# A change to a kernel

A Trainium2 kernel in Tile. Each change is traced through the code before it is run; then its result is given, and at the end why.

## The inputs

From the reference program:

~~~python
D_MODEL = 2048
BATCH = 1
SEQ = 256
DEPTH = 1
CHUNK = 64
M_WIDTH = D_MODEL // 2
R_WIDTH = D_MODEL - M_WIDTH
M_HEADS = 4
M_HEAD_DIM = M_WIDTH // M_HEADS
R_BLOCKS = 8
R_BLOCK_DIM = R_WIDTH // R_BLOCKS
CONV_WIDTH = 4
LRU_C = 8.0
N_GROUPS = 4
EXPERTS_PER_GROUP = 8
N_EXPERTS = N_GROUPS * EXPERTS_PER_GROUP
TOP_K = 2
D_EXPERT = D_MODEL // 4
MOE_BLOCK = 128
EPS = 1e-6
IN_SPLITS = [M_WIDTH, M_WIDTH, M_WIDTH, M_WIDTH, M_HEADS, M_HEADS, R_WIDTH, R_WIDTH]
IN_WIDTH = sum(IN_SPLITS)
kernel_name = 'hybrid_mlstm_rglru_hmoe_block'
_first_inputs = setup_inputs
_narrow_inputs = setup_inputs
~~~

The reference program's inputs, by name, type and shape:

~~~text
x: float32 [1, 256, 2048]
c: float32 [1, 2048]
w_ada: float32 [1, 2048, 12288]
b_ada: float32 [1, 12288]
w_in: float32 [1, 2048, 6152]
b_gates: float32 [1, 8]
conv_qk: float32 [1, 4, 2048]
mh_norm_g: float32 [1, 1024]
lru_conv_w: float32 [1, 4, 1024]
lru_conv_b: float32 [1, 1024]
w_lru_a: float32 [1, 8, 128, 128]
b_lru_a: float32 [1, 1024]
w_lru_x: float32 [1, 8, 128, 128]
b_lru_x: float32 [1, 1024]
lru_lambda: float32 [1, 1024]
lru_norm_g: float32 [1, 1024]
w_out: float32 [1, 2048, 2048]
w_group: float32 [1, 2048, 4]
b_group: float32 [1, 4]
w_router: float32 [1, 2048, 32]
b_router: float32 [1, 32]
w_e_gate: float32 [1, 32, 2048, 512]
w_e_up: float32 [1, 32, 2048, 512]
w_e_down: float32 [1, 32, 512, 2048]
final_g: float32 [2048]
~~~

## The kernel

This version passes the check below.

~~~python
from collections import deque
import numpy as np
import concourse.bass as bass
import concourse.tile as tile
from concourse import mybir
from concourse.bass import ds
from concourse._compat import with_exitstack
F32 = mybir.dt.float32
F32R = mybir.dt.float32r
I32 = mybir.dt.int32
AF = mybir.ActivationFunctionType
OP = mybir.AluOpType
AX = mybir.AxisListType
D = 2048
S = 256
NE = 32
FE = 512
EPS = 1e-6
ROUNDS = [[(30, 2), (31, 2)]]
ROUNDS += [[(0, 3), (15, 1)], [(7, 2), (14, 2)], [(1, 3), (16, 1)], [(2, 3), (17, 1)], [(8, 2), (13, 2)],
           [(3, 3), (18, 1)], [(4, 3), (19, 1)], [(9, 2), (12, 2)], [(5, 3), (20, 1)], [(10, 2), (11, 2)],
           [(22, 1), (23, 1), (24, 1), (25, 1)], [(6, 3), (21, 1)]]
LAST = [26, 27, 28, 29]
OVER = [30, 31, 0, 1, 2, 3, 4]
NR = len(ROUNDS)
NB = 1 + 2 * len(OVER)
OVER_AFTER = 2
F1 = 3
MIDS = (5640,)
EARLY = (2,)
THR = 53
ORDER = [(n + i, kk) for n in (0, 2) for kk in range(4) for i in range(2)]
ON_DVE = {2: (), 4: (1, 3), 3: (1, 3), 5: ()}
PREFETCH = 4
C_ID, C_SEL, C_LT, C_ONE, C_MASK, C_IOTA, C_SLOT = 0, 128, 176, 304, 432, 688, 817
C_E32 = C_SLOT + NR
C_KEY = C_E32 + 32
C_P = C_KEY + 64
C_TAB = C_P + 1
C_R8 = C_TAB + 384
C_RB = C_R8 + 8
C_KC = C_RB + NR
C_B0 = C_KC + 2
NCONST = C_B0 + 2
def constants():
    c = np.zeros((128, NCONST), np.float32)
    p = np.arange(128)
    c[:, C_ID:C_ID + 128] = np.eye(128)
    c[:, C_LT:C_LT + 128] = p[:, None] < p[None, :]
    c[:, C_ONE:C_ONE + 128] = 1.0
    for m in range(8):
        c[m::32, C_SEL + m] = 1.0
    c[:, C_SEL + 11] = 1.0
    c[:, C_MASK:C_MASK + 256] = np.where(np.arange(256)[None, :] >= p[:, None], 0.0, -1e30)
    c[:, C_IOTA:C_IOTA + 129] = np.arange(129)[None, :]
    c[:, C_SLOT:C_SLOT + NR] = p[:, None] + 128 * np.arange(NR)[None, :]
    e = np.arange(32)
    c[:, C_E32:C_E32 + 32] = e
    mul = np.where(e < 2, 0.0, 32.0)
    add = np.where(e < 2, -1.0 - e, 31.0 - e)
    c[:, C_KEY:C_KEY + 32] = mul
    c[:, C_KEY + 32:C_KEY + 64] = add
    c[:32, C_KC] = mul
    c[:32, C_KC + 1] = add
    c[:, C_P] = p
    base, cap, osh = np.zeros(32), np.zeros(32), np.zeros(32)
    for r, members in enumerate(ROUNDS):
        col = 0
        for rank, tiles in members:
            base[rank], cap[rank] = 128 * r + 32 * col, 32 * tiles
            col += tiles
        assert col == 4
    for i, rank in enumerate(LAST):
        base[rank], cap[rank] = 128 * NR + 32 * i, 32
    for i, rank in enumerate(OVER):
        osh[rank] = 128 * NR + 128 + 256 * i - cap[rank] - base[rank]
    for i, t in enumerate((base, cap, osh)):
        c[:32, C_TAB + 128 * i:C_TAB + 128 * i + 128] = t[:, None]
    c[:, C_B0:C_B0 + 2] = 1 + base[30:32]
    c[:, C_R8:C_R8 + 8] = 8 - np.arange(8)
    c[:, C_RB:C_RB + NR] = 128 * np.arange(NR)
    return c
@with_exitstack
def block_kernel(ctx, tc, x, c, w_ada, b_ada, w_in, b_gates, vec_a, vec_b, w_lru_a, w_lru_x, w_out,
                 w_rt, b_rt, w_e_gate, w_e_up, w_e_down, const, out):
    nc = tc.nc
    V, A, G, PE, SP = nc.vector, nc.scalar, nc.gpsimd, nc.tensor, nc.sync
    sb = ctx.enter_context(tc.tile_pool(name="sb", bufs=1))
    psum = ctx.enter_context(tc.tile_pool(name="psum", bufs=1, space=bass.MemoryType.PSUM))
    ctx.enter_context(tc.manual_schedule(engines={mybir.EngineType.SP, mybir.EngineType.PE}))
    def pa(shape=(128, 512), name="pa"):
        return psum.tile(list(shape), F32, name=name, tag="a", bufs=6)
    def pb(shape=(128, 512), name="pb"):
        return psum.tile(list(shape), F32, name=name, tag="b", bufs=2)
    def w2(shape, name, dt=F32):
        return sb.tile(list(shape), dt, name=name, tag="w2", bufs=8)
    def st(shape, name, tag=None, bufs=1, dt=F32):
        return sb.tile(list(shape), dt, name=name, tag=tag or name, bufs=bufs)
    def small(shape, name):
        return st([128] + shape, name)
    def tcopy(o, i):
        V.tensor_copy(o, i)
    side = deque()
    sums = deque()
    def step():
        for q in (sums, side):
            if q:
                g = q.popleft()
                if next(g, "end") != "end":
                    q.append(g)
    def drain():
        while side or sums:
            step()
    ring = deque(st([128, 4, 512], f"ring{i}") for i in range(8))
    def chunk(src, cond=None):
        t = ring[0]
        ring.rotate(-1)
        if cond is None:
            SP.dma_start(t, src)
        else:
            SP.dma_start(t, src, cond=cond)
        return t
    cs = st([128, NCONST], "cs")
    c_sb = st([128, 16], "c_sb")
    X = st([128, 2, D], "X", "S1")
    SP.dma_start(c_sb, c.rearrange("(p k) -> p k", k=16))
    ident = cs[:, C_ID:C_ID + 128]
    ones = cs[:, C_ONE:C_ONE + 128]
    va = w2([128, 128], "va")
    vb = w2([32, 128], "vb")
    bg = st([128, 8], "bg")
    brt = st([128, 36], "brt")
    wg = st([128, 16, 8], "wg")
    wlru = st([128, 2, 8, 128], "wlru", "V8")
    wr = st([128, 16, 36], "wr")
    arow = {}
    def ada_start(sec):
        b = st([128, 512], "brow", bufs=2)
        V.memset(b, 0.0)
        A.dma_start(b[0:4, :], b_ada[sec * D:sec * D + D].rearrange("(a n) -> a n", a=4))
        arow[sec] = b
    A.dma_start(cs[:, :C_LT], const[:, :C_LT])
    ada_start(1)
    ada_start(0)
    A.dma_start(va, vec_a)
    A.dma_start(vb, vec_b)
    A.dma_start(bg, b_gates.to_broadcast([128, 8]))
    A.dma_start(brt, b_rt.to_broadcast([128, 36]))
    epsc = st([128, 2], "epsc")
    V.memset(epsc[:, 0:1], EPS)
    V.memset(epsc[:, 1:2], 1e-30)
    eps = epsc[:, 0:1]
    th = st([128, 16], "th16")
    A.activation(th, c_sb, AF.Tanh, scale=0.5)
    V.scalar_tensor_tensor(th, th, 1.0, c_sb, op0=OP.add, op1=OP.mult)
    cz = st([128, 16, 36], "cz")
    V.memset(cz, 0.0)
    V.tensor_scalar(cz[:, :, 3], th, 0.5, None, op0=OP.mult)
    oz = cs[:, C_SEL + 8:C_SEL + 44]
    ada = st([128, 6, 16], "ada")
    adx = st([128, 2, 16], "adx")
    def ada_w(sec, n, kk):
        col = sec * D + n * 512
        return chunk(w_ada[:, col:col + 512].rearrange("(p k) n -> p k n", k=16)[:, kk * 4:kk * 4 + 4])
    def ada_now(sec, n, ps):
        for kk in range(4):
            w = ada_w(sec, n, kk)
            for j in range(4):
                PE.matmul(ps[32 * j:32 * j + 32], cz[:, kk * 4 + j, 3 - n:35 - n], w[:, j], start=kk == 0, stop=kk == 3)
            yield
    def ada_quarters(sec, n, ps):
        row = w2([128, 512], "row")
        V.tensor_tensor(row, ps, arow[sec], op=OP.add)
        yield
        pc = pb([128, 4])
        for j in range(4):
            js = slice(j * 128, j * 128 + 128)
            PE.matmul(pc[:, j:j + 1], row[:, js], cs[:, C_SEL + n:C_SEL + n + 1], start=True, stop=True)
        one = 1.0 if sec == 1 else 0.0
        V.tensor_scalar(ada[:, sec, n * 4:n * 4 + 4], pc, one, None, op0=OP.add)
    def ada_sum(sec, n, acc, ps):
        yield
        if acc is not None:
            PE.matmul(ps[0:32], oz[:, 3 - n:35 - n], acc, start=False, stop=True, skip_group_check=True)
        if n < 3:
            return
        row = w2([128, 512], "row")
        V.tensor_tensor(row, ps, arow[sec], op=OP.add)
        yield
        one = 1.0 if sec in (1, 4) else 0.0
        for o, perm in ((ada[:, sec], False),) + (((adx[:, sec - 3], True),) if sec in (3, 4) else ()):
            pc = pb([128, 4, 4])
            for j in range(4):
                PE.matmul(pc[:, :, j], row[:, j::4] if perm else row[:, j * 128:j * 128 + 128],
                          cs[:, C_SEL:C_SEL + 4], start=True, stop=True)
            V.tensor_scalar(o, pc.rearrange("p a b -> p (a b)"), one, None, op0=OP.add)
            yield
    def ada_later():
        for sec in (2, 4, 3, 5):
            ada_start(sec)
            ps = pa()
            accs = {}
            for n, kk in ORDER:
                if kk == 0 and n in ON_DVE[sec]:
                    accs[n] = st([128, 512], "acc", bufs=2)
                acc = accs.get(n)
                w = ada_w(sec, n, kk)
                for j in range(4):
                    k = kk * 4 + j
                    if acc is None:
                        PE.matmul(ps[32 * j:32 * j + 32], cz[:, k, 3 - n:35 - n], w[:, j], start=k < 4 and n == 0,
                                  stop=n == 2 and kk == 3 and 3 in ON_DVE[sec] or n == 3 and kk == 3)
                    elif k == 0:
                        V.tensor_scalar(acc, w[:, j], cz[:, k, 3:4], None, op0=OP.mult)
                    else:
                        V.scalar_tensor_tensor(acc, w[:, j], cz[:, k, 3:4], acc, op0=OP.mult, op1=OP.add)
                if kk == 3 and (acc is not None or n == 3):
                    sums.append(ada_sum(sec, n, acc, ps))
                yield
    later = ada_later()
    def bcast(cols, pool=pb):
        p = pool([128, 4, 128])
        for j in range(4):
            PE.transpose(p[:, j], cols[:, j:j + 1].to_broadcast([128, 128]), ident)
        return p.rearrange("p a b -> p (a b)")
    def rstd_of(ss, n, name):
        r = st(list(ss.shape), name)
        A.activation(r, ss, AF.Sqrt, scale=1.0 / n, bias=eps[:ss.shape[0]])
        V.reciprocal(r, r)
        return r
    ss1 = st([128, 2], "ss1")
    xT = st([128, 16, S], "xT", "S2")
    def load_x():
        for h in range(2):
            SP.dma_start(X[:, h], x[h * 128:(h + 1) * 128])
        for h in range(2):
            A.activation(xT[:, 8 * h:8 * h + 8].rearrange("p a b -> p (a b)"), X[:, h], AF.Square,
                         accum_out=ss1[:, h:h + 1])
        r1 = rstd_of(ss1, D, "r1")
        for h in range(2):
            V.tensor_scalar(X[:, h], X[:, h], r1[:, h:h + 1], None, op0=OP.mult)
    def x_transposed(k0):
        for k in range(k0, k0 + 4, 2):
            p = pb([128, 2, S])
            for i in range(2):
                for h in range(2):
                    PE.transpose(p[:, i, h * 128:h * 128 + 128], X[:, h, (k + i) * 128:(k + i + 1) * 128], ident)
            for i in range(2):
                A.activation(xT[:, k + i], p[:, i], AF.Copy, scale=ada[:, 1, k + i:k + i + 1])
    HH = st([128, 16, S], "HH", "S3", dt=F32R)
    HL = st([128, 16, S], "HL", "S4", dt=F32R)
    def modulate(n):
        for k in range(4 * n, 4 * n + 4):
            A.activation(HH[:, k], xT[:, k], AF.Identity, bias=ada[:, 0, k:k + 1])
            V.scalar_tensor_tensor(HL[:, k], xT[:, k], ada[:, 0, k:k + 1], HH[:, k], op0=OP.add, op1=OP.subtract)
    col = st([128, 160], "col")
    hb = st([128, 3, 8], "hb")
    ls4 = st([128, 2, 8], "ls4")
    msel = st([4, 4, 128], "msel")
    cw_qk = lambda tap, ch: col[:, tap * 16 + ch:tap * 16 + ch + 1]
    cw_r = lambda tap, ch: col[:, 64 + tap * 8 + ch:64 + tap * 8 + ch + 1]
    cb_r = lambda ch: col[:, 96 + ch:97 + ch]
    lng = lambda ch: col[:, 128 + ch:129 + ch]
    def log_sigmoid(o, z, name):
        sh = list(z.shape)
        m, e, w, q = (st(sh, f"{name}{i}") for i in range(4))
        V.tensor_scalar(m, z, -1.0, None, op0=OP.mult)
        V.tensor_tensor(m, z, m, op=OP.min)
        A.activation(e, m, AF.Exp)
        V.tensor_scalar(w, e, 1.0, None, op0=OP.add)
        V.tensor_scalar(q, w, -1.0, None, op0=OP.add)
        V.tensor_tensor(q, e, q, op=OP.subtract)
        V.reciprocal(e, w)
        V.tensor_tensor(q, q, e, op=OP.mult)
        A.activation(w, w, AF.Ln)
        V.tensor_tensor(q, w, q, op=OP.add)
        V.tensor_scalar(m, z, 0.0, None, op0=OP.min)
        V.tensor_tensor(o, m, q, op=OP.subtract)
    def vectors():
        p = pb([128, 160])
        PE.transpose(p[:, :128], va, ident)
        PE.transpose(p[:, 128:160], vb, ident[:32, :32])
        tcopy(col, p)
        V.tensor_scalar(hb[:, 0:2], col[:, 104:120], 0.5, None, op0=OP.mult)
        V.tensor_scalar(hb[:, 2], col[:, 136:144], 0.5, None, op0=OP.mult)
    def decay():
        log_sigmoid(ls4[:, 0], col[:, 120:128], "lsl")
        V.tensor_scalar(ls4[:, 0], ls4[:, 0], 4.0, None, op0=OP.mult)
        V.tensor_scalar(ls4[:, 1], ls4[:, 0], -1.0, None, op0=OP.mult)
        V.tensor_scalar(msel, ident[:4, :4, None].to_broadcast([4, 4, 128]), -1.0, None, op0=OP.mult)
    mx = st([4, S], "mx")
    gcols = st([128, 2, 2, 4], "gcols")
    def gates():
        wz = w2([128, 16, 32], "wz")
        V.memset(wz, 0.0)
        tcopy(wz[:, :, 0:8], wg)
        yield
        z = st([128, 2, 8], "gz")
        p = pb([128, S])
        for k in range(16):
            o = p[32 * (k % 4):32 * (k % 4) + 32]
            PE.matmul(o, wz[:, k], HH[:, k].bitcast(F32), start=k < 4, stop=False)
            PE.matmul(o, wz[:, k], HL[:, k].bitcast(F32), start=False, stop=k >= 12)
        zr = w2([128, S], "zr")
        tcopy(zr, p)
        yield
        p = pb([128, 2, 8])
        for h in range(2):
            PE.matmul(p[:, h], zr[:, h * 128:h * 128 + 128], cs[:, C_SEL:C_SEL + 8], start=True, stop=True)
        V.tensor_tensor(z, p, bg[:, None].to_broadcast([128, 2, 8]), op=OP.add)
        lf = st([128, 2, 4], "lf")
        log_sigmoid(lf, z[:, :, 4:8], "lsf")
        yield
        gl, fa, om = (w2([4, 2, S], n) for n in ("gl", "fa", "om"))
        for i, t in enumerate((z[:, :, 0:4], lf)):
            p = pb([4, S])
            for h in range(2):
                PE.transpose(p[:, h * 128:h * 128 + 128], t[:, h], ident)
            tcopy(gl[:, i], p)
        V.memset(om[:, 0], 1.0)
        V.tensor_tensor_scan(fa[:, 0], om[:, 0], gl[:, 1], 0.0, op0=OP.mult, op1=OP.add)
        V.tensor_tensor(fa[:, 1], gl[:, 0], fa[:, 0], op=OP.subtract)
        V.tensor_tensor_scan(mx, om[:, 0], fa[:, 1], 0.0, op0=OP.mult, op1=OP.max)
        V.tensor_tensor(om[:, 1], fa[:, 0], mx, op=OP.add)
        A.activation(om[:, 1], om[:, 1], AF.Exp, scale=-1.0)
        yield
        p = pb([128, 2, 2, 4])
        for i, q in enumerate((fa, om)):
            for h in range(2):
                PE.transpose(p[:, i, h], q[:, 1, h * 128:h * 128 + 128], ident[:4, :4])
        tcopy(gcols, p)
    def split(s):
        ws = st([128, 2, 512], "ws", bufs=5, dt=F32R)
        A.activation(ws[:, 0], s, AF.Copy)
        V.tensor_tensor(ws[:, 1], s, ws[:, 0], op=OP.subtract)
        return ws[:, 0], ws[:, 1]
    def by_channel(ps, kk, col0, mid=None):
        w = chunk(w_in[kk * 512:kk * 512 + 512, col0:col0 + 512].rearrange("(k p) n -> p k n", p=128))
        for j in range(4):
            if mid and j == 1:
                mid()
            wh, wl = split(w[:, j])
            k = kk * 4 + j
            for ch in range(4):
                o = ps[ch // 2][:, ch % 2]
                cc = slice(ch * 128, ch * 128 + 128)
                PE.matmul(o, wh[:, cc], HH[:, k], start=k == 0 and ch % 2 == 0, stop=False, skip_group_check=True)
                PE.matmul(o, wh[:, cc], HL[:, k], start=False, stop=False, skip_group_check=True)
                PE.matmul(o, wl[:, cc], HH[:, k], start=False, stop=k == 15, skip_group_check=True)
    def by_token(ps, w, AH, AL, ka, first, last, mid=None):
        for j in range(4):
            if mid and j == 2:
                mid()
            wh, wl = split(w[:, j])
            for h in range(2):
                t = slice(h * 128, h * 128 + 128)
                PE.matmul(ps[h], AH[:, ka + j, t], wh, start=first and j == 0, stop=False)
                PE.matmul(ps[h], AL[:, ka + j, t], wh, start=False, stop=False)
                PE.matmul(ps[h], AH[:, ka + j, t], wl, start=False, stop=last and j == 3)
    done = [0]
    def between():
        step()
        done[0] += 1
        for _ in range((done[0] < THR) + (done[0] < 37 and done[0] % 6 == 0)):
            next(later, None)
    def w_in_group(col0, evac):
        ps = [pa([128, 2, S]) for _ in range(2)]
        for kk in range(4):
            by_channel(ps, kk, col0, step if col0 in MIDS else None)
            between()
        for ch in range(4):
            evac(ch, ps[ch // 2][:, ch % 2])
    def conv(o, ps, w, bias):
        if bias is None:
            A.activation(o, ps, AF.Copy, scale=w(3))
        else:
            A.activation(o, ps, AF.Identity, scale=w(3), bias=bias)
        for tap in (2, 1, 0):
            s = 3 - tap
            V.scalar_tensor_tensor(o[:, s:], ps[:, :S - s], w(tap), o[:, s:], op0=OP.mult, op1=OP.add)
    def evac_xr(g):
        def f(ch, ps):
            n = g * 4 + ch
            conv(XR[:, n], ps, lambda tap: cw_r(tap, n), cb_r(n))
        return f
    def evac_gr(g):
        def f(ch, ps):
            n = g * 4 + ch
            t = w2([128, S], "t1")
            u = w2([128, S], "t2")
            A.activation(t, ps, AF.Square, scale=0.044715 ** 0.5)
            V.scalar_tensor_tensor(u, t, 1.0, ps, op0=OP.add, op1=OP.mult)
            A.activation(u, u, AF.Tanh, scale=0.7978845608028654)
            V.scalar_tensor_tensor(GR[:, n], u, 1.0, ps, op0=OP.add, op1=OP.mult)
        return f
    def lru(g):
        for m in range(2):
            ns = (4 * g + 2 * m, 4 * g + 2 * m + 1)
            pz = [pb([128, 2, S]) for _ in range(2)]
            for gi in range(2):
                for i, n in enumerate(ns):
                    PE.matmul(pz[gi][:, i], wlru[:, gi, n], XR[:, n], start=True, stop=True)
            tx, a, tt, a2 = (LT[:, m, i] for i in range(4))
            for i, n in enumerate(ns):
                A.activation(a2[:, i], pz[0][:, i], AF.Tanh, scale=0.5, bias=hb[:, 0, n:n + 1])
                A.activation(tx[:, i], pz[1][:, i], AF.Tanh, scale=0.5, bias=hb[:, 1, n:n + 1])
            for i, n in enumerate(ns):
                A.activation(a[:, i], a2[:, i], AF.Exp, scale=ls4[:, 0, n:n + 1], bias=ls4[:, 0, n:n + 1])
                A.activation(tt[:, i], a2[:, i], AF.Tanh, scale=ls4[:, 1, n:n + 1], bias=ls4[:, 1, n:n + 1])
            yield
        tx, a, tt, a2 = (LT[:, :, i].rearrange("p m b s -> p m (b s)") for i in range(4))
        A.activation(a2, a, AF.Square)
        V.scalar_tensor_tensor(tt, a2, 1.0, tt, op0=OP.add, op1=OP.mult)
        A.activation(tt, tt, AF.Sqrt, scale=0.0625, bias=epsc[:, 1:2])
        xr = XR[:, 4 * g:4 * g + 4].rearrange("p (m b) s -> p m (b s)", m=2)
        V.scalar_tensor_tensor(tx, tx, 1.0, xr, op0=OP.add, op1=OP.mult)
        V.tensor_tensor(tx, tx, tt, op=OP.mult)
        for n in range(4):
            V.tensor_tensor_scan(XR[:, 4 * g + n], LT[:, n // 2, 1, n % 2], LT[:, n // 2, 0, n % 2], 0.0,
                                 op0=OP.mult, op1=OP.add)
        yield
    def lru_norm():
        sq = []
        for pair in range(4):
            a = XR[:, 2 * pair:2 * pair + 2]
            V.tensor_tensor(a, a, GR[:, 2 * pair:2 * pair + 2], op=OP.mult)
            sq.append(w2([128, 512], "sq"))
            A.activation(sq[-1], a.rearrange("p a b -> p (a b)"), AF.Square)
        yield
        for pair in range(4):
            pq = pb()
            PE.matmul(pq, ones, sq[pair], start=True, stop=True)
            A.activation(sq[pair], pq, AF.Sqrt, scale=1.0 / 128, bias=eps)
        yield
        for pair in range(4):
            V.reciprocal(sq[pair], sq[pair])
            for i, n in enumerate((2 * pair, 2 * pair + 1)):
                V.scalar_tensor_tensor(GR[:, n], XR[:, n], lng(n), sq[pair][:, i * S:i * S + S], op0=OP.mult, op1=OP.mult)
            yield
    def evac_qk(which, g):
        def f(ch, ps):
            n = g * 4 + ch
            t = w2([128, S], "t1")
            u = w2([128, S], "t2")
            conv(t, ps, lambda tap: cw_qk(tap, which * 8 + n), None)
            A.activation(u, t, AF.Tanh, scale=0.5)
            V.scalar_tensor_tensor(QK[:, which, n], u, 1.0, t, op0=OP.add, op1=OP.mult)
        return f
    dn = st([128, 4, 8], "dn")
    PT = {}
    def scores(hd):
        mask = cs[:, C_MASK:C_MASK + 256]
        pm = pb([128, S])
        PE.matmul(pm, msel[:, hd], mx, start=True, stop=True)
        P = PT[hd] = w2([128, 384], "P")
        V.tensor_tensor(P[:, :256], pm, mask, op=OP.add)
        V.tensor_tensor(P[:, 256:], pm[:, 128:], mask[:, :128], op=OP.add)
        for h in range(2):
            r = P[:, :256] if h == 0 else P[:, 256:]
            A.activation(r, r, AF.Exp, bias=gcols[:, 0, h, hd:hd + 1])
        pS = pb([128, 384])
        for h in range(2):
            o = pS[:, :256] if h == 0 else pS[:, 256:]
            for d in range(2):
                PE.matmul(o, QK[:, 1, hd * 2 + d, h * 128:h * 128 + 128], QK[:, 0, hd * 2 + d, h * 128:],
                          start=d == 0, stop=d == 1)
        V.scalar_tensor_tensor(P, pS, 1.0 / 64, P, op0=OP.mult, op1=OP.mult)
        yield
    def values(hd):
        P = PT[hd]
        for t in range(2):
            po = pb([128, 257])
            for h in range(t + 1):
                lh = P[:, t * 128:t * 128 + 128] if h == 0 else P[:, 256:]
                PE.matmul(po, lh, va_aug[:, h, hd], start=h == 0, stop=h == t)
            i = hd * 2 + t
            tcopy(HR[:, t, hd], po[:, :256])
            tcopy(dn[:, 0, i:i + 1], po[:, 256:257])
            j = w2([128, 256], "tj")
            A.activation(j, HR[:, t, hd], AF.Square, accum_out=dn[:, 1, i:i + 1])
            tcopy(dn[:, 2, i:i + 1], gcols[:, 1, t, hd:hd + 1])
        yield
        if hd < 3:
            return
        V.tensor_scalar(dn[:, 3], dn[:, 0], -1.0, None, op0=OP.mult)
        V.tensor_tensor(dn[:, 0], dn[:, 0], dn[:, 3], op=OP.max)
        V.tensor_tensor(dn[:, 0], dn[:, 0], dn[:, 2], op=OP.max)
        V.reciprocal(dn[:, 0], dn[:, 0])
        V.tensor_tensor(dn[:, 1], dn[:, 1], dn[:, 0], op=OP.mult)
        V.tensor_tensor(dn[:, 1], dn[:, 1], dn[:, 0], op=OP.mult)
        A.activation(dn[:, 1], dn[:, 1], AF.Sqrt, scale=1.0 / 256, bias=eps)
        V.reciprocal(dn[:, 1], dn[:, 1])
        V.tensor_tensor(dn[:, 0], dn[:, 0], dn[:, 1], op=OP.mult)
        for i in range(8):
            V.tensor_scalar(HR[:, i % 2, i // 2], HR[:, i % 2, i // 2], dn[:, 0, i:i + 1], None, op0=OP.mult)
    def evac_o(g):
        def f(ch, ps):
            A.activation(TO[:, g * 4 + ch], ps, AF.Tanh, scale=0.5)
        return f
    def ym():
        for n in range(8):
            p = pb([128, S])
            for t in range(2):
                PE.transpose(p[:, t * 128:t * 128 + 128], HR[:, t, n // 2, (n % 2) * 128:(n % 2) * 128 + 128], ident)
            V.scalar_tensor_tensor(TO[:, n], TO[:, n], 1.0, p, op0=OP.add, op1=OP.mult)
            A.activation(YM[:, 0, n], TO[:, n], AF.Copy, scale=hb[:, 2, n:n + 1])
            V.scalar_tensor_tensor(YM[:, 1, n], TO[:, n], hb[:, 2, n:n + 1], YM[:, 0, n], op0=OP.mult,
                                   op1=OP.subtract)
            if n % 2:
                yield
    first = [(4104, evac_xr(0)), (4616, evac_xr(1)), (5128, evac_gr(0))]
    pss = [[pa([128, 2, S]) for _ in range(2)] for _ in first]
    for sec in (1, 0):
        ps = pb()
        for i, _ in enumerate(ada_now(sec, 0, ps)):
            if sec == 0 and i == 2:
                vectors()
                x_transposed(0)
        if sec == 1:
            load_x()
        for _ in ada_quarters(sec, 0, ps):
            pass
    modulate(0)
    for kk in range(4):
        go = lambda i, mid=None: by_channel(pss[i], kk, first[i][0], mid)
        if kk == 3:
            for i in range(3):
                go(i)
            decay()
            SP.dma_start(wlru[:, 0], w_lru_a.rearrange("n c d -> c n d"))
            SP.dma_start(wlru[:, 1], w_lru_x.rearrange("n c d -> c n d"))
            SP.dma_start(cs[:, C_LT:], const[:, C_LT:])
            SP.dma_start(wg, w_in[:, 4096:4104].rearrange("(k p) n -> p k n", p=128))
            SP.dma_start(wr, w_rt.rearrange("(k p) n -> p k n", p=128))
            break
        pss1 = [pb() for _ in range(2)]
        a1, a0 = (ada_now(sec, kk + 1, p) for sec, p in zip((1, 0), pss1))
        q1, q0 = (ada_quarters(sec, kk + 1, p) for sec, p in zip((1, 0), pss1))
        go(0)
        for _ in range(3):
            next(a1)
        go(1)
        next(a1)
        next(q1)
        next(a1, None)
        next(a0)
        next(a0)
        next(q1, None)
        x_transposed(4 * kk + 4)
        early = kk in EARLY
        if early:
            go(2)
        next(a0)
        next(a0)
        next(q0)
        def mid():
            next(q0, None)
            modulate(kk + 1)
        if early:
            mid()
        else:
            go(2, mid)
    XG = st([128, 2, 8, S], "XG", "S1")
    XR, GR = XG[:, 0], XG[:, 1]
    LT = st([128, 2, 4, 2, S], "LT", "S2")
    for (_, evac), ps in zip(first, pss):
        for ch in range(4):
            evac(ch, ps[ch // 2][:, ch % 2])
    side.append(g for i in range(2) for g in lru(i))
    w_in_group(5640, evac_gr(1))
    drain()
    side += [gates(), lru_norm()]
    QK = st([128, 2, 8, S], "QK", "S2")
    for which in range(2):
        for g in range(2):
            w_in_group(which * 1024 + g * 512, evac_qk(which, g))
    drain()
    side += [scores(hd) for hd in range(4)]
    va_aug = st([128, 2, 4, 257], "va_aug", "V8")
    V.memset(va_aug[:, :, :, 256:257], 1.0)
    for g in range(2):
        ps = [pa() for _ in range(2)]
        for kk in range(4):
            w = chunk(w_in[kk * 512:kk * 512 + 512, 2048 + g * 512:2560 + g * 512]
                      .rearrange("(k p) n -> p k n", p=128))
            by_token(ps, w, HH, HL, kk * 4, kk == 0, kk == 3)
            between()
        for h in range(2):
            A.activation(va_aug[:, h, 2 * g:2 * g + 2, 0:256], ps[h].rearrange("p (a b) -> p a b", a=2), AF.Copy)
    HR = XR.rearrange("p (t h a) s -> p t h (a s)", t=2, h=4)
    drain()
    TO = st([128, 8, S], "TO", "S2")
    side += [values(hd) for hd in range(4)]
    w_in_group(3072, evac_o(0))
    w_in_group(3584, evac_o(1))
    YR = st([128, 2, 8, S], "YR", "S4", dt=F32R)
    for k in range(8):
        A.activation(YR[:, 0, k], GR[:, k], AF.Copy)
        V.tensor_tensor(YR[:, 1, k], GR[:, k], YR[:, 0, k], op=OP.subtract)
    YM = st([128, 2, 8, S], "YM", "S3", dt=F32R)
    drain()
    side.append(ym())
    ss2 = st([128, 2, 4], "ss2")
    lg = st([128, 2, 36], "lg")
    plg = pa([128, 2, 36])
    shw = st([128, 36], "shw")
    def w_out_chunk(ps, n, kk):
        w = chunk(w_out[kk * 512:kk * 512 + 512, n * 512:n * 512 + 512].rearrange("(k p) n -> p k n", p=128))
        Y = YM if kk < 2 else YR
        by_token(ps, w, Y[:, 0], Y[:, 1], kk % 2 * 4, kk == 2, kk == 1, step)
        between()
    def gate_row(n):
        g1 = w2([128, 512], "g1")
        A.activation(g1, bcast(ada[:, 2, n * 4:n * 4 + 4]), AF.Copy)
        return g1
    def residual(ps, n, g1):
        ns = slice(n * 512, n * 512 + 512)
        for h in range(2):
            t = w2([128, 512], "t512")
            V.tensor_tensor(t, ps[h], g1, op=OP.mult)
            V.tensor_tensor(X1[:, h, ns], X1[:, h, ns], t, op=OP.add)
            A.activation(t, X1[:, h, ns], AF.Square, accum_out=ss2[:, h, n:n + 1])
    def router(n):
        yield
        xts = []
        for i in range(2):
            p = pb([128, 2, S])
            xt = w2([128, 2, S], "xt")
            k = n * 4 + i * 2
            for j in range(2):
                for h in range(2):
                    PE.transpose(p[:, j, h * 128:h * 128 + 128], X1[:, h, (k + j) * 128:(k + j + 1) * 128], ident)
            V.tensor_tensor(xt, p, ada[:, 4, k:k + 2, None].to_broadcast([128, 2, S]), op=OP.mult)
            xts.append(xt)
            yield
        for i in range(2):
            for j in range(2):
                k = n * 4 + i * 2 + j
                for h in range(2):
                    PE.matmul(plg[:, h], xts[i][:, j, h * 128:h * 128 + 128], wr[:, k], start=k == 0 and h == 0,
                              stop=k == 15, skip_group_check=True)
    def shift_logits():
        yield
        while sums:
            yield
        psh = pb([128, 36])
        for k in range(16):
            PE.matmul(psh, ada[:, 3, k:k + 1].to_broadcast([128, 128]), wr[:, k], start=k == 0, stop=k == 15)
        V.tensor_tensor(shw, psh, brt, op=OP.add)
        yield
    ps = [[pa() for _ in range(2)] for _ in range(2)]
    for kk in (2, 3):
        for n in range(2):
            w_out_chunk(ps[n], n, kk)
    drain()
    X1 = st([128, 2, D], "X1", "S2")
    for h in range(2):
        G.dma_start(X1[:, h], x[h * 128:(h + 1) * 128])
    for n in range(2):
        w_out_chunk(ps[n], n, 0)
        g1 = gate_row(n)
        w_out_chunk(ps[n], n, 1)
        residual(ps[n], n, g1)
        side.append(router(n))
    side.append(shift_logits())
    for n in (2, 3):
        ps = [pa() for _ in range(2)]
        for kk in (2, 3, 0):
            w_out_chunk(ps, n, kk)
        g1 = gate_row(n)
        w_out_chunk(ps, n, 1)
        if n == 3:
            drain()
        residual(ps, n, g1)
        if n == 2:
            side.append(router(n))
    def fill(n=1):
        for _ in range(n):
            step()
            next(later, None)
    for i, _ in enumerate(router(3)):
        if i == 1:
            fill()
    fill(F1)
    ssum = st([128, 2], "ssum")
    V.tensor_reduce(ssum, ss2, axis=AX.X, op=OP.add)
    r2 = rstd_of(ssum, D, "r2")
    for h in range(2):
        V.scalar_tensor_tensor(lg[:, h], plg[:, h], r2[:, h:h + 1], shw, op0=OP.mult, op1=OP.add)
    def bc(a, n):
        return a[:, :, None].to_broadcast([128, 2, n])
    rev = cs[:, None, C_R8:C_R8 + 8].to_broadcast([128, 2, 8])
    def first_max(hot, m, p, n, name):
        V.tensor_reduce(m, p, axis=AX.X, op=OP.max)
        q = small([2, n], name + "q")
        V.tensor_tensor(q, p, bc(m, n), op=OP.is_equal)
        V.tensor_tensor(q, q, rev[:, :, :n], op=OP.mult)
        i = small([2], name + "i")
        V.tensor_reduce(i, q, axis=AX.X, op=OP.max)
        V.tensor_tensor(hot, rev[:, :, :n], bc(i, n), op=OP.is_equal)
    def softmax(e, l, m, n, name):
        V.tensor_tensor(e, l, bc(m, n), op=OP.subtract)
        A.activation(e, e, AF.Exp)
        t = small([2], name + "s")
        V.tensor_reduce(t, e, axis=AX.X, op=OP.add)
        V.reciprocal(t, t)
        V.tensor_tensor(e, e, bc(t, n), op=OP.mult)
    hg = small([2, 4], "hg")
    gm = small([2], "gm")
    first_max(hg, gm, lg[:, :, 0:4], 4, "gf")
    le4 = small([2, 4, 8], "le4")
    hg4 = hg[:, :, :, None].to_broadcast([128, 2, 4, 8])
    V.tensor_tensor(le4, lg[:, :, 4:36].rearrange("p h (g e) -> p h g e", g=4), hg4, op=OP.mult)
    el, el2 = small([2, 8], "el"), small([2, 8], "el2")
    V.tensor_reduce(el, le4.rearrange("p h g e -> p h e g"), axis=AX.X, op=OP.add)
    h1, h2 = small([2, 8], "h1"), small([2, 8], "h2")
    m1, m2 = small([2], "m1"), small([2], "m2")
    first_max(h1, m1, el, 8, "e1")
    V.scalar_tensor_tensor(el2, h1, -1e30, el, op0=OP.mult, op1=OP.add)
    first_max(h2, m2, el2, 8, "e2")
    wt = small([2, 2], "wt")
    def choice_weights():
        gp, ep, t = small([2, 4], "gp"), small([2, 8], "ep"), small([2, 8], "ept")
        softmax(gp, lg[:, :, 0:4], gm, 4, "gs")
        softmax(ep, el, m1, 8, "es")
        pg, p1, p2, sw = (small([2], n) for n in ("pg", "p1", "p2", "sw"))
        V.tensor_reduce(pg, gp, axis=AX.X, op=OP.max)
        V.tensor_reduce(p1, ep, axis=AX.X, op=OP.max)
        V.tensor_tensor(t, ep, h2, op=OP.mult)
        V.tensor_reduce(p2, t, axis=AX.X, op=OP.add)
        V.tensor_tensor(sw, p1, p2, op=OP.add)
        V.reciprocal(sw, sw)
        V.tensor_tensor(sw, sw, pg, op=OP.mult)
        V.tensor_tensor(wt[:, 0], p1, sw, op=OP.mult)
        V.tensor_tensor(wt[:, 1], p2, sw, op=OP.mult)
    M = small([2, 2, 4, 8], "M")
    for i, hh in enumerate((h1, h2)):
        V.tensor_tensor(M[:, i], hg4, hh[:, :, None, :].to_broadcast([128, 2, 4, 8]), op=OP.mult)
    Mf = M.rearrange("p i h g e -> p i h (g e)")
    MS = small([2, 32], "MS")
    V.tensor_tensor(MS, Mf[:, 0], Mf[:, 1], op=OP.add)
    XN = st([128, 2, 4, 4, 128], "XN", "S1")
    def normed(kk):
        for h in range(2):
            s = X1[:, h, kk * 512:kk * 512 + 512].rearrange("t (p j) -> t j p", j=4)
            A.activation(XN[:, h, kk], s, AF.Copy, scale=r2[:, h:h + 1])
    def one_hot(posc, first=0):
        iota = cs[:, C_IOTA + first:C_IOTA + first + 128]
        one = w2([128, 2, 128], "one")
        two = st([128, 2, 128], "two", bufs=2)
        for h in range(2):
            V.tensor_scalar(one[:, h], iota, posc(0, h), None, op0=OP.is_equal)
            V.scalar_tensor_tensor(two[:, h], iota, posc(1, h), one[:, h], op0=OP.is_equal, op1=OP.add)
        return two
    def gather(which):
        XE = [st([128, 8, 128], f"XE{i}", "ws", bufs=5) for i in range(2)]
        for kk in range(4):
            p = pb([128, 4, 128])
            for j in range(4):
                for h in range(2):
                    PE.matmul(p[:, j], XN[:, h, kk, j], which[:, h], start=h == 0, stop=h == 1)
            for j in range(4):
                k = kk * 4 + j
                if j % 2:
                    A.activation(XE[k // 8][:, k % 8], p[:, j], AF.Identity, scale=adx[:, 1, k:k + 1],
                                 bias=adx[:, 0, k:k + 1])
                else:
                    V.tensor_scalar(XE[k // 8][:, k % 8], p[:, j], adx[:, 1, k:k + 1], adx[:, 0, k:k + 1],
                                    op0=OP.mult, op1=OP.add)
            yield XE
    for kk in range(4):
        normed(kk)
    pcnt = pb([128, 33], name="pcnt")
    for h in range(2):
        PE.matmul(pcnt[:, 0:32], ones, MS[:, h], start=h == 0, stop=h == 1)
    for h in range(2):
        PE.matmul(pcnt[:32, 32:33], MS[:, h], ones[:, 0:1], start=h == 0, stop=h == 1)
    ppre = pb([128, 2, 32])
    lt = cs[:, C_LT:C_LT + 128]
    PE.matmul(ppre[:, 0], lt, MS[:, 0], start=True, stop=True)
    PE.matmul(ppre[:, 1], lt, MS[:, 1], start=True, stop=False)
    PE.matmul(ppre[:, 1], ones, MS[:, 0], start=False, stop=True)
    cnt = small([33], "cnt")
    tcopy(cnt[:, 0:32], pcnt[:, 0:32])
    keyc = st([32, 1], "keyc")
    V.tensor_scalar(keyc, pcnt[:32, 32:33], cs[:32, C_KC:C_KC + 1], cs[:32, C_KC + 1:C_KC + 2], op0=OP.mult, op1=OP.add)
    key = small([32], "key")
    V.tensor_tensor(key, cnt[:, 0:32], cs[:, C_KEY:C_KEY + 32], op=OP.mult)
    V.tensor_tensor(key, key, cs[:, C_KEY + 32:C_KEY + 64], op=OP.add)
    cmp = st([32, 32], "cmp")
    V.tensor_scalar(cmp, key[:32], keyc, None, op0=OP.is_lt)
    pre = small([2, 32], "pre")
    tcopy(pre, ppre)
    pre0, posx, pos0 = small([2, 2], "pre0"), small([2, 2, 2], "posx"), small([2, 2], "pos0")
    V.tensor_tensor(pre0, pre[:, :, 0:2], cs[:, None, C_B0:C_B0 + 2].to_broadcast([128, 2, 2]), op=OP.add)
    V.scalar_tensor_tensor(pre0, pre[:, :, 0:2], 64.0, pre0, op0=OP.is_lt, op1=OP.mult)
    for i in range(2):
        V.tensor_tensor(posx[:, i], Mf[:, i, :, 0:2], pre0, op=OP.mult)
    V.tensor_reduce(pos0, posx, axis=AX.X, op=OP.add)
    gather0 = gather(one_hot(lambda i, h: pos0[:, i, h:h + 1], 1))
    prk = pb([32, 32])
    PE.matmul(prk, ones[:32, :32], cmp, start=True, stop=True)
    hot = st([32, 32], "hot")
    V.tensor_scalar(hot, prk, cs[:32, C_P:C_P + 1], None, op0=OP.is_equal)
    XE = next(gather0)
    ptab = pb([128, 3, 32])
    for i in range(3):
        PE.matmul(ptab[:, i], cs[:32, C_TAB + 128 * i:C_TAB + 128 * i + 128], hot, start=True, stop=True)
    tab = small([3, 32], "tab")
    tcopy(tab, ptab)
    posf = small([2, 32], "posf")
    tabb = lambda i: tab[:, i:i + 1].to_broadcast([128, 2, 32])
    V.tensor_tensor(posf, pre, tabb(1), op=OP.is_ge)
    V.tensor_tensor(posf, posf, tabb(2), op=OP.mult)
    V.tensor_tensor(posf, posf, pre, op=OP.add)
    V.tensor_tensor(posf, posf, tabb(0), op=OP.add)
    pm2 = small([2, 2, 32], "pm2")
    for i in range(2):
        V.tensor_tensor(pm2[:, i], Mf[:, i], posf, op=OP.mult)
    PW = small([2, 2, 2], "PW")
    V.tensor_reduce(PW[:, 0], pm2, axis=AX.X, op=OP.add)
    choice_weights()
    tcopy(PW[:, 1], wt)
    posr = small([4, NR], "posr")
    V.tensor_tensor(posr, PW[:, 0].rearrange("p i h -> p (i h)")[:, :, None].to_broadcast([128, 4, NR]),
                    cs[:, None, C_RB:C_RB + NR].to_broadcast([128, 4, NR]), op=OP.subtract)
    fill(16)
    drain()
    g2 = st([128, D], "g2", "V8")
    def g2_rows(n):
        A.activation(g2[:, n * 512:n * 512 + 512], bcast(ada[:, 5, n * 4:n * 4 + 4]), AF.Copy)
    eidf = st([32, 2], "eidf")
    j32 = st([32, 32], "j32")
    V.scalar_tensor_tensor(j32, hot, 1.0, cs[:32, C_E32:C_E32 + 32], op0=OP.mult, op1=OP.mult, accum_out=eidf[:, 0:1])
    V.scalar_tensor_tensor(j32, hot, 1.0, cnt[:32, 0:32], op0=OP.mult, op1=OP.mult, accum_out=eidf[:, 1:2])
    eidr = st([1, 2, 32], "eidr")
    eid = st([1, 2, 32], "eid", dt=I32)
    rows = [st([128, 2, S], f"rows{q}", "brow", bufs=2) for q in range(2)]
    def tables():
        peid = pb([1, 2, 32])
        for i in range(2):
            PE.transpose(peid[:, i], eidf[:, i:i + 1], ident[:32, :32])
        tcopy(eidr, peid)
        tcopy(eid, eidr)
        for q in range(2):
            p = pb([128, 2, S])
            for i in range(2):
                for h in range(2):
                    PE.transpose(p[:, i, h * 128:h * 128 + 128],
                                 PW[:, q, i, h:h + 1].to_broadcast([128, 128]), ident)
            A.activation(rows[q], p, AF.Copy)
    C2 = st([128, 2, S], "C2", "msel", dt=F32R)
    def spread(slot, C):
        cw = w2([128, 2, S], "cw")
        w = st([128, 2], "sw_", bufs=2)
        for i in range(2):
            V.scalar_tensor_tensor(cw[:, i], rows[0][:, i], slot, rows[1][:, i], op0=OP.is_equal, op1=OP.mult,
                                   accum_out=w[:, i:i + 1])
        V.tensor_tensor(w[:, 0:1], w[:, 0:1], w[:, 1:2], op=OP.add)
        V.tensor_scalar(cw[:, 0], rows[0][:, 0], slot, None, op0=OP.is_equal)
        V.scalar_tensor_tensor(C, rows[0][:, 1], slot, cw[:, 0], op0=OP.is_equal, op1=OP.add)
        return C, w[:, 0:1]
    late = deque()
    def experts(members, XE, Cw, done=None, ahead=iter(()), before=iter(())):
        def prod(o, lhs, part, kk, first, last):
            ws = [(m[0], m[1], m[2](part, kk)) for m in members]
            for j in range(4):
                for c0, width, w in ws:
                    PE.matmul(o[c0:c0 + width], lhs(kk, j)[:, c0:c0 + width], w[:, j], start=first and j == 0,
                              stop=last and j == 3)
            while late:
                late.popleft()()
        def combine(n, pd):
            ns = slice(n * 512, n * 512 + 512)
            C, sw = Cw
            y = w2([128, 512], "y")
            V.scalar_tensor_tensor(y, pd, sw, g2[:, ns], op0=OP.mult, op1=OP.mult)
            ys = [w2([128, 512], f"ys{i}", F32R) for i in range(2)]
            A.activation(ys[0], y, AF.Copy)
            V.tensor_tensor(ys[1], y, ys[0], op=OP.subtract)
            def f():
                for h in range(2):
                    pc = pa()
                    for q in range(2):
                        PE.matmul(pc, C[:, h * 128:h * 128 + 128], ys[q], start=q == 0, stop=q == 1)
                    V.tensor_tensor(X1[:, h, ns], X1[:, h, ns], pc, op=OP.add)
                    if done:
                        done(h, n)
            late.append(f)
        pg_, pu = pa(), pa()
        for o, part in ((pg_, 0), (pu, 1)):
            for kk in range(4):
                next(before, None)
                prod(o, lambda a, b: XE[a // 2][:, (a * 4 + b) % 8], part, kk, kk == 0, kk == 3)
        hs = w2([128, 512], "hs")
        A.activation(hs, pg_, AF.Silu)
        V.tensor_tensor(hs, hs, pu, op=OP.mult)
        got = next(ahead, None)
        got = next(ahead, got)
        p = pb([128, 4, 128])
        for f in range(4):
            PE.transpose(p[:, f], hs[:, f * 128:f * 128 + 128], ident)
        hT = w2([128, 4, 128], "hT")
        A.activation(hT, p, AF.Copy)
        for got in ahead:
            pass
        for n in range(4):
            pd = pa()
            prod(pd, lambda a, b: hT[:, b], 2, n, True, True)
            combine(n, pd)
        return got
    def weights(e, cond=None):
        cache = {}
        def f(part, kk):
            if (part, kk) not in cache:
                if part == 2:
                    s = w_e_down[e].rearrange("a (f p) n -> p (a f) n", p=128)[:, :, kk * 512:kk * 512 + 512]
                else:
                    s = (w_e_gate, w_e_up)[part][e].rearrange("a (k p j) n -> p (a k) j n", p=128, j=4)[:, kk]
                count[0] += 1
                if count[0] in (3, 5):
                    more = st([128, 2, 4, 512], f"more{count[0]}", "S4" if count[0] == 3 else "S3")
                    ring.extendleft(more[:, i] for i in range(2))
                cache[part, kk] = chunk(s, cond)
            return cache[part, kk]
        return f
    count = [0]
    def members_of(r):
        ms, c0 = [], 0
        for rank, tiles in ROUNDS[r]:
            if rank >= 30:
                w = weights(ds(rank - 30, 1))
            else:
                e = SP.value_load(eid[0:1, 0, rank:rank + 1], min_val=0, max_val=NE - 1)
                n = SP.value_load(eid[0:1, 1, rank:rank + 1], min_val=0, max_val=S)
                w = weights(ds(e, 1), n > 0)
            for t in range(tiles):
                ms.append((c0, 32, w))
                c0 += 32
        return ms
    def overflow_tables():
        ov = st([1, 2, 32], "ov")
        V.tensor_tensor(ov[:, 0], cnt[0:1, 0:32], tab[0:1, 1], op=OP.is_gt)
        V.tensor_reduce(ov[:, 1, 0:1], ov[:, 0], axis=AX.X, op=OP.max)
        V.tensor_scalar(ov[:, 1, 0:1], ov[:, 1, 0:1], float(NB), None, op0=OP.mult)
        V.tensor_scalar(ov[:, 1, 1:5], eidr[:, 1, LAST[0]:LAST[0] + 4], 0.0, None, op0=OP.is_gt)
        V.tensor_reduce(ov[:, 1, 5:6], ov[:, 1, 0:5], axis=AX.X, op=OP.max)
        tcopy(on, ov[:, 1, 5:6])
        tcopy(oe[:, 0, :, 0], eidr[:, 0, LAST[0]:LAST[0] + 4])
        tcopy(oe[:, 1, :, 0], ov[:, 1, 1:5])
        for i, rank in enumerate(OVER):
            cap = 64 if rank >= 30 else 96
            for b in (2 * i + 1, 2 * i + 2):
                tcopy(oe[:, 0, :, b], eidr[:, 0, rank:rank + 1].to_broadcast([1, 4]))
                V.tensor_scalar(oe[:, 1, :, b], eidr[:, 1, rank:rank + 1].to_broadcast([1, 4]),
                                float(cap + 128 * (b - 2 * i - 1)), None, op0=OP.is_gt)
        V.tensor_scalar(opos, PW[:, 0].rearrange("p i h -> p (i h)"), float(-128 * NR), None, op0=OP.add)
        V.tensor_scalar(oslot, cs[:, C_P:C_P + 1], float(128 * NR), None, op0=OP.add)
    on = st([1, 1], "on", dt=I32)
    oe = st([1, 2, 4, NB], "oe", dt=I32)
    opos = small([4], "opos")
    oslot = small([1], "oslot")
    def overflow(C):
        nov = nc.values_load(on, min_val=0, max_val=NB, skip_runtime_bounds_check_because="it is 0, 1 or NB")
        with tc.For_i(0, nov, 1) as b:
            ms = []
            for m in range(4):
                e = SP.value_load(oe[0:1, 0, m, ds(b, 1)], min_val=0, max_val=NE - 1)
                more = SP.value_load(oe[0:1, 1, m, ds(b, 1)], min_val=0, max_val=1)
                ms.append((32 * m, 32, weights(ds(e, 1), more > 0)))
            for XE in gather(one_hot(lambda i, h: opos[:, i * 2 + h:i * 2 + h + 1])):
                pass
            experts(ms, XE, spread(oslot, C))
            while late:
                late.popleft()()
            V.tensor_scalar(opos, opos, -128.0, None, op0=OP.add)
            V.tensor_scalar(oslot, oslot, 128.0, None, op0=OP.add)
    ss3 = st([128, 2, 4], "ss3")
    fg = {}
    def finish(h, n):
        ns = slice(n * 512, n * 512 + 512)
        if h == 0:
            fg[n] = bcast(col[:, 144 + n * 4:148 + n * 4])
        j = w2([128, 512], "j3")
        A.activation(j, X1[:, h, ns], AF.Square, accum_out=ss3[:, h, n:n + 1])
        V.tensor_tensor(X1[:, h, ns], X1[:, h, ns], fg[n], op=OP.mult)
    def hot_of(r):
        return one_hot(lambda i, h: posr[:, i * 2 + h, r:r + 1])
    def spread_of(r):
        return spread(cs[:, C_SLOT + r:C_SLOT + r + 1], C2[:, r % 2])
    Cw = []
    def begin():
        next(gather0)
        yield
        next(gather0)
        yield
        next(gather0)
        yield
        tables()
        yield
        for n in range(4):
            g2_rows(n)
            if n == 1:
                Cw.extend(spread_of(0))
                yield
        yield
        overflow_tables()
    ms = members_of(0)
    for r in range(NR):
        last = r == NR - 1
        if last:
            ahead = iter(())
        else:
            hot_r = hot_of(r + 1)
            ahead = gather(hot_r)
        XE_next = experts(ms, XE, Cw, finish if last else None, ahead, begin() if r == 0 else iter(()))
        XE = XE_next
        if not last:
            Cw = spread_of(r + 1)
            ms = members_of(r + 1)
        if r == OVER_AFTER:
            while late:
                late.popleft()()
            heads = [m for i, m in enumerate(ms) if i == 0 or ms[i - 1][2] is not m[2]]
            ahead_of = [(p_, kk, m) for p_ in range(2) for kk in range(4) for m in heads]
            for p_, kk, m in ahead_of[:PREFETCH]:
                m[2](p_, kk)
            kept = [ring.pop() for _ in range(PREFETCH)]
            overflow(C2[:, r % 2])
            ring.extend(reversed(kept))
    while late:
        late.popleft()()
    s3 = st([128, 2], "s3")
    for h in range(2):
        V.tensor_reduce(s3[:, h:h + 1], ss3[:, h], axis=AX.X, op=OP.add)
    r3 = rstd_of(s3, D, "r3")
    for h in range(2):
        for n in range(2):
            ns = slice(n * 1024, n * 1024 + 1024)
            if n == 0:
                A.activation(X1[:, h, ns], X1[:, h, ns], AF.Copy, scale=r3[:, h:h + 1])
            else:
                V.tensor_scalar(X1[:, h, ns], X1[:, h, ns], r3[:, h:h + 1], None, op0=OP.mult)
            (SP, A)[n].dma_start(out[h * 128:(h + 1) * 128, ns], X1[:, h, ns])
def arrays_of(inputs):
    a = {k: np.ascontiguousarray(np.asarray(v)) for k, v in inputs.items()}
    rows = lambda n: a[n][0].reshape(-1, 128)
    return {
        "x": a["x"][0], "c": a["c"][0], "w_ada": a["w_ada"][0], "b_ada": a["b_ada"][0], "w_in": a["w_in"][0],
        "b_gates": a["b_gates"],
        "vec_a": np.concatenate([rows(n) for n in ("conv_qk", "lru_conv_w", "lru_conv_b", "b_lru_a", "b_lru_x",
                                                   "lru_lambda")]),
        "vec_b": np.concatenate([rows(n) for n in ("lru_norm_g", "mh_norm_g")]
                                + [a["final_g"].reshape(16, 128)]),
        "w_lru_a": a["w_lru_a"][0], "w_lru_x": a["w_lru_x"][0], "w_out": a["w_out"][0],
        "w_rt": np.concatenate([a["w_group"][0], a["w_router"][0]], axis=1),
        "b_rt": np.concatenate([a["b_group"], a["b_router"]], axis=1),
        "w_e_gate": a["w_e_gate"][0], "w_e_up": a["w_e_up"][0], "w_e_down": a["w_e_down"][0],
        "const": constants(),
    }
def kernel(**inputs):
    import concourse.bacc as bacc
    from concourse.bass_utils import run_bass_kernel_spmd
    nc = bacc.Bacc("TRN2", target_bir_lowering=False, num_devices=1)
    arrays, args = {}, []
    for name, a in arrays_of(inputs).items():
        arrays[f"in_{name}_dram"] = a
        args.append(nc.dram_tensor(f"in_{name}_dram", a.shape, mybir.dt.from_np(a.dtype), kind="ExternalInput").ap())
    args.append(nc.dram_tensor("out_0_dram", (S, D), F32, kind="ExternalOutput").ap())
    with tile.TileContext(nc) as tc:
        block_kernel(tc, *args)
    r = run_bass_kernel_spmd(nc, [arrays], core_ids=[0])
    return r.results[0]["out_0_dram"].reshape(1, S, D)
~~~

## The check

Each version is built for the chip and then run in the instruction-level simulator with its race detector on. The run must end, and the outputs must be finite and agree with the reference within bounds. A version can fail by a data race, a semaphore race, a deadlock, NaN or inf, wrong values, a read of memory that it has not written, or a refusal by the build. The simulator fills memory that was never written with NaN and refuses most reads of bytes that still belong to an earlier tile. Tile gives a tile its slot at its first write; tiles of one tag take their slots in the order in which the code first writes them, while other ready work may be reordered; a deadlock over slots is found when the kernel is built.

## Change 1, to the kernel above

~~~diff
--- before.py
+++ after.py
@@ -181,7 +181,10 @@
     def ada_sum(sec, n, acc, ps):
         yield
         if acc is not None:
-            PE.matmul(ps[0:32], oz[:, 3 - n:35 - n], acc, start=False, stop=True, skip_group_check=True)
+            for j in range(4):
+                js = slice(j * 128, j * 128 + 128)
+                PE.matmul(ps[32 * j:32 * j + 32, js], oz[:, 3 - n:35 - n], acc[:, js], start=False, stop=True,
+                          skip_group_check=True)
         if n < 3:
             return
         row = w2([128, 512], "row")
@@ -386,12 +389,7 @@
     def evac_gr(g):
         def f(ch, ps):
             n = g * 4 + ch
-            t = w2([128, S], "t1")
-            u = w2([128, S], "t2")
-            A.activation(t, ps, AF.Square, scale=0.044715 ** 0.5)
-            V.scalar_tensor_tensor(u, t, 1.0, ps, op0=OP.add, op1=OP.mult)
-            A.activation(u, u, AF.Tanh, scale=0.7978845608028654)
-            V.scalar_tensor_tensor(GR[:, n], u, 1.0, ps, op0=OP.add, op1=OP.mult)
+            A.activation(GR[:, n], ps, AF.Gelu_apprx_tanh)
         return f
     def lru(g):
         for m in range(2):
@@ -411,7 +409,7 @@
         tx, a, tt, a2 = (LT[:, :, i].rearrange("p m b s -> p m (b s)") for i in range(4))
         A.activation(a2, a, AF.Square)
         V.scalar_tensor_tensor(tt, a2, 1.0, tt, op0=OP.add, op1=OP.mult)
-        A.activation(tt, tt, AF.Sqrt, scale=0.0625, bias=epsc[:, 1:2])
+        A.activation(tt, tt, AF.Sqrt, scale=0.25, bias=epsc[:, 1:2])
         xr = XR[:, 4 * g:4 * g + 4].rearrange("p (m b) s -> p m (b s)", m=2)
         V.scalar_tensor_tensor(tx, tx, 1.0, xr, op0=OP.add, op1=OP.mult)
         V.tensor_tensor(tx, tx, tt, op=OP.mult)
@@ -441,10 +439,8 @@
         def f(ch, ps):
             n = g * 4 + ch
             t = w2([128, S], "t1")
-            u = w2([128, S], "t2")
             conv(t, ps, lambda tap: cw_qk(tap, which * 8 + n), None)
-            A.activation(u, t, AF.Tanh, scale=0.5)
-            V.scalar_tensor_tensor(QK[:, which, n], u, 1.0, t, op0=OP.add, op1=OP.mult)
+            A.activation(QK[:, which, n], t, AF.Silu)
         return f
     dn = st([128, 4, 8], "dn")
     PT = {}
@@ -464,7 +460,7 @@
             for d in range(2):
                 PE.matmul(o, QK[:, 1, hd * 2 + d, h * 128:h * 128 + 128], QK[:, 0, hd * 2 + d, h * 128:],
                           start=d == 0, stop=d == 1)
-        V.scalar_tensor_tensor(P, pS, 1.0 / 64, P, op0=OP.mult, op1=OP.mult)
+        V.scalar_tensor_tensor(P, pS, 1.0 / 16, P, op0=OP.mult, op1=OP.mult)
         yield
     def values(hd):
         P = PT[hd]
@@ -643,9 +639,13 @@
         yield
         while sums:
             yield
+        t = w2([128, 16, 36], "shw16") if False else st([128, 16, 36], "cz")
+        V.tensor_tensor(t, wr, ada[:, 3, :, None].to_broadcast([128, 16, 36]), op=OP.mult)
+        u = small([36], "shu")
+        V.tensor_reduce(u, t.rearrange("p k n -> p n k"), axis=AX.X, op=OP.add)
+        yield
         psh = pb([128, 36])
-        for k in range(16):
-            PE.matmul(psh, ada[:, 3, k:k + 1].to_broadcast([128, 128]), wr[:, k], start=k == 0, stop=k == 15)
+        PE.matmul(psh, ones, u, start=True, stop=True)
         V.tensor_tensor(shw, psh, brt, op=OP.add)
         yield
     ps = [[pa() for _ in range(2)] for _ in range(2)]
~~~

### Trace

1. The hunks in order.
   - `ada_sum`: one matmul `ps[0:32]` becomes four, `ps[32 * j:32 * j + 32, js]`, on the same tag "a" bank, reading slices of `acc`.
   - `evac_gr`: two "w2" tiles and four instructions become one `Gelu_apprx_tanh` into `GR[:, n]`.
   - `lru`: the Sqrt scale goes from 0.0625 to 0.25.
   - `evac_qk`: the "t2" tile and its Tanh become `AF.Silu` into `QK[:, which, n]`.
   - `scores`: the factor goes from 1/64 to 1/16.
   - `shift_logits`: a tile `st([128, 16, 36], "cz")`, a `small([36], "shu")`, a V multiply, a V reduce, one more `yield`, and one `ones` matmul in place of sixteen.

2. `ada_sum`, values. `oz[:, 3 - n:35 - n]` has its column of ones at index n, because `c[:, C_SEL + 11] = 1.0` is index 3 of `oz`. Each new matmul therefore adds the partition sum of `acc[:, js]` to row 32j+n, columns js. The readout multiplies by `cs[:, C_SEL:C_SEL + 4]`, set by `c[m::32, C_SEL + m] = 1.0`, which sums rows n, 32+n, 64+n and 96+n. Each column is still added exactly once, so the quadrant chosen is immaterial.

3. `ada_sum`, accumulate bits. Are all four quadrants open for adding? For sections 4 and 3, `ON_DVE` is (1, 3), so n=0 is on PE. Its kk=0 matmuls have `start=k < 4 and n == 0` for j=0..3, one per quadrant, each over all 512 columns. The Trainium skill's PSUM page says a matmul without `first_mm` adds where the bit is set, and any matmul write sets the bits of its columns. No later start touches the bank before the sums, so the additions land. The n=3 sum issues after the n=2, kk=3 matmuls, and `row` reads `ps` after all four pieces. `skip_group_check=True` stays on each piece. The operands are fp32 with K=128 and M=32, and outputs start at 0/32/64/96. This place closes.

4. `evac_gr` with `lru`. The old value was (1+tanh(0.7978845608·x(1+0.044715x²)))·x, which is 2·gelu; the new one is gelu, half as large. The `lru` root goes from 0.25·sqrt(1−a²) to 0.5·sqrt(1−a²), doubling `tx`; the scan is linear with initial value 0.0, so `XR` doubles. The only meeting point is `V.tensor_tensor(a, a, GR[...])` in `lru_norm`, where the product is unchanged before `eps` is applied. Both `evac_gr(0)` and `evac_gr(1)` use the new form. The source is PSUM on ScalarE and the output is fp32 SBUF, which is legal. Removed "w2" tiles only ease that tag.

5. `evac_qk` with `scores`. The old `QK` was (tanh(t/2)+1)·t = 2·silu(t); the new one is silu(t). The product of q and k falls by 4, and 1/64·4 = 1/16, which is 1/sqrt(256). `QK` is read only in `scores`. `t` is still written by `conv` before the Silu. This agrees.

6. `shift_logits`, arithmetic. `t = wr * ada[:, 3, k]`, reduced over k to `u` [128, 36], then `ones` sums over partitions and broadcasts. That equals the old sum over k of `ada[:, 3, k]` broadcast against `wr[:, k]`. The values agree up to rounding. `while sums: yield` still precedes the read of section 3.

7. `shift_logits`, the slot. `st(..., "cz")` uses `tag=tag or name` and `bufs=1`, so it shares the one slot of the earlier `cz = st([128, 16, 36], "cz")`. The first write of `t` must wait until every access of the old `cz` is finished. Is the old `cz` finished by then?
   Its readers are `ada_now` and `ada_later`: `cz[:, k, 3 - n:35 - n]` on PE, and `cz[:, k, 3:4]` on V for the DVE sections. `ada_later` yields 4 sections × 16 entries of `ORDER` = 64 chunks; section 5 is chunks 49..64, all on PE since `5: ()`.

8. Counting `next(later)`. `between()` runs 4 times for `w_in_group(5640, ...)`, 16 for the four QK groups (20), 8 for the value groups (28), 8 for the two o groups (36), and 16 for `w_out` (52). Each call advances one chunk while `done[0] < THR` (53), so 52, plus one extra at done = 6, 12, 18, 24, 30 and 36, so 6 more. After the last `w_out_chunk`, 58 chunks are emitted. Chunks 59..64 are left; they are section 5, n=2 and 3, kk=1..3 (the 11th to 16th of the section). They are emitted only by `fill()`, `fill(F1)` and `fill(16)`, which come after `router(3)` begins.

9. When `t` is written. `side.append(shift_logits())` stands after n=0 and n=1, at done=44, with 50 chunks emitted, so fourteen section 5 chunks are still to come. Its steps run in the n=2 and n=3 loops, two `step()` calls per chunk. At the latest they run in `if n == 3: drain()`, which empties `side` and does not advance `later`. So `t`, `u` and `PE.matmul(psh, ones, u, ...)` are all emitted before chunk 59. Could `sums` hold `shift_logits` back past that? No: `drain` loops `while side or sums`, so it ends with both empty.

10. Following the wait. V's write of `t` needs the "cz" slot, which is freed after chunks 59..64 have read the old `cz` on PE. PE is under `manual_schedule(engines={SP, PE})`, so its stream keeps code order: the `psh` matmul stands before those chunks. `psh` needs `u`, `u` needs `t`, `t` needs the slot, and the slot needs matmuls queued behind `psh`. That is a cycle. Reordering V's work does not break it, since the closing edge is in PE's fixed order. The next thing on PE also depends on it: `lg` needs `shw`, and gather and expert work lies behind.

11. Could the old `cz` instead be overwritten early, giving wrong values? The slot is not handed over before its accessors are done, so the cycle takes precedence over a stale read. "shu" is 144 bytes and the "cz" tag does not grow, so space is not a concern.

12. Weighing. The algebra of Gelu, Silu, scales and split sums balances, and the new operands are legal. The one fault is the reuse of tag "cz" while section 5 still reads the old tile. It holds on every schedule because PE keeps code order. The forecast is a slot deadlock, found when the kernel is built.

Verdict before the run: it deadlocks (chance of passing: 4 in 100).

### Result

The version deadlocked.

~~~text
DeadlockException: Deadlock detected!
Tile cz_4545 (needed by I-4546, InstTensorTensor from kernel.py::643) is waiting for a slot of tag 'cz' (without tag= or offset=, a tile's tag is its name) of pool 'sb' (bufs=1); all of that tag's slots are held by cz_99.
Tile ws_4683 (needed by I-4684, InstActivation from kernel.py::337) is waiting for a slot of tag 'ws' (without tag= or offset=, a tile's tag is its name) of pool 'sb' (bufs=5); all of that tag's slots are held by ws_4614, ws_4623, ws_4640, ws_4649, ws_4674.
If the tiles on a line above must be live at the same time, raise bufs= for their tag or give some of them another tag.
  line 1070, in kernel: with tile.TileContext(nc) as tc:
~~~

## Trying a fix

Steps 7 to 10 found it: `cz_4545`, first written by `InstTensorTensor`, waits for `cz_99`, still needed by section 5. `ws_4683` waits behind five held "ws" slots. The product needs storage whose earlier readers all precede `psh` on PE; "ws" gives that without growing.

~~~diff
--- before.py
+++ after.py
@@ -640,5 +640,5 @@
         while sums:
             yield
-        t = w2([128, 16, 36], "shw16") if False else st([128, 16, 36], "cz")
+        t = st([128, 16, 36], "shw16", "ws", bufs=5)
         V.tensor_tensor(t, wr, ada[:, 3, :, None].to_broadcast([128, 16, 36]), op=OP.mult)
         u = small([36], "shu")
~~~

The "ws" slots are released by `by_token` matmuls already ahead of `psh` in PE's order, and `t` is released by the V reduce, so no edge returns to later section 5 matmuls. The tile takes 2304 of a slot's 4096 bytes, adding no space; only "shu" is new. Remaining risks are the interleaving with `split` on that tag and value differences from Gelu or the reordered logit sum, which the deadlock hid. Both look small. Chance of passing: 87 in 100.

The patched version passed the check.

The run confirms that moving the product off "cz" removes the cycle; the passing values cover the other hunks together, none of them alone, and the patched version was not run on a chip. The patch cures the fault and keeps every part of the change. Its cost is that `t` holds one of the five "ws" slots that `split` rotates through until the V reduce has read it. A tag of its own would also serve, if 2304 more bytes fit.

## Why change 1 failed

The rule comes from the code and the check's text: `st` uses `tag=tag or name` and `bufs=1`, so a second tile of that name waits for the last reader of the first, while `manual_schedule` keeps PE in code order. Before the change the sixteen matmuls read `ada` and `wr` directly, so nothing ahead of section 5's matmuls on PE needed the slot.

On a chip. The build stops while the instructions are being ordered, so no program exists and nothing reaches a chip.

The trace in hindsight. Steps 7 to 10 decided it: the slot, the readers left in section 5, and PE's fixed order. The counts of 52 and 58, and of 50 emitted at done=44, recount correctly. Chunks 59..64 are a safe bound. More exactly, `t` is written in the `between()` of the second n=2 chunk, with 45 + 6 = 51 chunks emitted, and `psh` in the next one, before chunk 53; the readers left behind it are 53 to 64.

Step 10 has one false aside: "The next thing on PE also depends on it: `lg` needs `shw`". `lg` is written by `V.scalar_tensor_tensor`, and next on PE stand chunk 53's matmuls, held only by queue order. The 'ws' line is not foreseen; it is likely a consequence, with weight splits held for matmuls queued behind the stalled PE.

The deadlock settles step 11's doubt between a wait and an early overwrite. The algebra of steps 2 to 6 fits the patched version, which keeps all of those edits and passes.

To carry over. When a new tile takes the tag of an old one with bufs=1, count which reads of the old tile are still to be emitted at the new first write, and whether any sits on a code-ordered engine behind an instruction that needs the new tile, directly or through other tiles, as `psh` needs `t` through `u`.
